# A change to a kernel

A Trainium2 kernel in Tile. Each change is traced through the code before it is run; then its result is given, and at the end why.

## The inputs

From the reference program:

~~~python
D_MODEL = 1024
BATCH = 1
SEQ = 256
DEPTH = 2
SGU_CHUNK = 128
SGU_GROUPS = 4
SGU_WIDTH = 512
SGU_GROUP_W = SGU_WIDTH // SGU_GROUPS
SSM_WIDTH = 512
SSM_GROUP = 16
SSM_GROUPS = SSM_WIDTH // SSM_GROUP
SSM_STATE = 64
DT_MIN = 0.001
DT_MAX = 0.1
ATT_HEADS = 8
HEAD_DIM = 64
ATT_WIDTH = ATT_HEADS * HEAD_DIM
MOBA_BLOCK = 256
MOBA_TOPK = 3
Q_CHUNK = 128
N_BRANCH = 3
IN_COLS = 2 * SGU_WIDTH + SSM_WIDTH + 3 * ATT_WIDTH + N_BRANCH * D_MODEL
D_FF = -(-8 * D_MODEL // (3 * 256)) * 256
DN_ALPHA = (2 * DEPTH) ** 0.25
DN_BETA = (8 * DEPTH) ** -0.25
LN_EPS = 1e-5
NEG_INF = -1e30
kernel_name = "gated_hybrid_gmlp_s5_moba_deepnorm"
~~~

The reference program's inputs, by name, type and shape:

~~~text
x: float32 [1, 256, 1024]
w_in: float32 [2, 1024, 6144]
sgu_ln_g: float32 [2, 512]
sgu_ln_b: float32 [2, 512]
sgu_w: float32 [2, 4, 128, 128]
sgu_b: float32 [2, 4, 128]
ssm_lambda_re: float32 [2, 32, 64]
ssm_lambda_im: float32 [2, 32, 64]
ssm_log_dt: float32 [2, 32]
ssm_b_re: float32 [2, 32, 64, 16]
ssm_b_im: float32 [2, 32, 64, 16]
ssm_c_re: float32 [2, 32, 16, 64]
ssm_c_im: float32 [2, 32, 16, 64]
ssm_d: float32 [2, 512]
glu_w: float32 [2, 512, 512]
glu_b: float32 [2, 512]
w_branch_a: float32 [2, 512, 1024]
w_branch_b: float32 [2, 512, 1024]
w_branch_c: float32 [2, 512, 1024]
w_out: float32 [2, 1024, 1024]
ln1_g: float32 [2, 1024]
ln1_b: float32 [2, 1024]
ffn_w1: float32 [2, 1024, 2816]
ffn_w3: float32 [2, 1024, 2816]
ffn_w2: float32 [2, 2816, 1024]
ln2_g: float32 [2, 1024]
ln2_b: float32 [2, 1024]
~~~

## The kernel

This version passes the check below. Parts that the changes do not touch are left out, as marked.

~~~python
import math
from contextlib import ExitStack
import concourse.bass as bass
import concourse.tile as tile
from concourse import mybir
from concourse._compat import with_exitstack
from concourse.masks import make_identity
F32 = mybir.dt.float32
F32R = mybir.dt.float32r
I32 = mybir.dt.int32
AF = mybir.ActivationFunctionType
OP = mybir.AluOpType
AX = mybir.AxisListType
P = 128
D = 1024
S = 256
DEPTH = 2
KD = D // P
FFT = 22
ALPHA = (2 * DEPTH) ** 0.25
EPS = 1e-5
GC = 0.044715
# ... lines 23 to 31 stand in the diff
    plan = []
    plan += [("in_as", 2560, q) for q in range(4)]
    plan += [("in_as", 1024, q) for q in range(4)]
    plan += [("in_as", 512, q) for q in range(4)]
    plan += [("in_ws", P * m, 0) for m in range(4)]
    plan += [("in_ws", 2048 + P * m, 0) for m in range(4)]
    plan += [("in_ws", 1536 + P * m, 0) for m in range(4)]
    for b in (0, 2):
        if b == 2:
# ... lines 41 to 50 left out
    done = 0
    for i in range(9):
        m = 4 + 2 * i
        plan += [("w1", m, 0), ("w1", m + 1, 0), ("w3", m, 0), ("w3", m + 1, 0)]
        plan += [("w2", kk, 0) for kk in range(done, done + W2_STEP[i])]
        done += W2_STEP[i]
    plan += [("w2", kk, 0) for kk in range(done, FFT)]
# ... lines 58 to 60 left out
class Weights:
    def __init__(self, nc, pool, wts):
        self.nc, self.pool, self.wts = nc, pool, wts
        self.n = DEPTH * NPC
        self.raw, self.split = {}, {}
        self.nr = self.ns = self.at = self.fin = 0
    def load(self, upto):
        while self.nr < min(upto, self.n):
            t = self.pool.tile([P, 1024], F32, tag="raw", name=f"raw{self.nr}", bufs=RAW)
# ... lines 70 to 73 left out
    def parts(self, i):
        return [slice(0, 512), slice(512, 1024)] if i == 0 else [slice(0, 1024)]
    def advance(self):
        nc = self.nc
        while self.ns < min(self.at + LOOK, self.fin + NSP, self.n):
# ... lines 79 to 83 left out
            for p in self.parts(i):
                nc.scalar.activation(hi[:, p], t[:, p], AF.Copy)
                nc.vector.tensor_tensor(lo[:, p], t[:, p], hi[:, p].bitcast(F32), OP.subtract)
            self.split[i] = (hi, lo)
            self.ns += 1
            self.load(i + 1 + RAW)
# ... lines 90 to 94 left out
    def finish(self):
        self.fin += 1
        self.advance()
class Flow:
    def __init__(self):
        self.pos, self.n, self.events = 0.0, 0, []
    def at(self, t, f):
        self.events.append((t, self.n, f))
        self.n += 1
    def after(self, d, f):
        self.at(self.pos + d, f)
    def tick(self, d=0.5):
        self.pos += d
        while True:
            due = [e for e in self.events if e[0] <= self.pos + 1e-9]
            if not due:
                return
            e = min(due, key=lambda e: e[:2])
            self.events.remove(e)
            e[2]()
@with_exitstack
def tile_hybrid_trunk(ctx: ExitStack, tc: tile.TileContext, x, xt, wts, prm, sbc, sgw, sgb, lng, sgl, out):
    nc = tc.nc
    V, A, G, T_ = nc.vector, nc.scalar, nc.gpsimd, nc.tensor
    cp = ctx.enter_context(tc.tile_pool(name="cp", bufs=1))
    wp = ctx.enter_context(tc.tile_pool(name="wp", bufs=1))
    sp = ctx.enter_context(tc.tile_pool(name="sp", bufs=1))
    psum = ctx.enter_context(tc.tile_pool(name="psum", bufs=1, space=bass.MemoryType.PSUM))
    ctx.enter_context(tc.manual_schedule())
    def work(tag, shape=(P, 512), name=None, bufs=2):
        return sp.tile(list(shape), F32, tag=tag, name=name or tag, bufs=bufs)
    banks = list(range(8))
    def bank(name):
        n = banks.pop(0)
        return psum.tile([P, 512], F32, tag=f"b{n}", name=name), lambda: banks.append(n)
# ... lines 130 to 136 stand in the diff
    dist = cp.tile([P, 384], F32, name="dist")
    mhalf = cp.tile([P, 1], F32, name="mhalf")
    xtmp = [sp.tile([P, 1024], F32, tag=n, name=f"xt{t}") for t, n in enumerate(("kT", "qT"))]
    def load_xt(t, h):
        nc.sync.dma_start(xtmp[t][:, 512 * h:512 * h + 512], xt[t][:, 512 * h:512 * h + 512])
    load_xt(0, 0)
    W.load(1)
    load_xt(1, 0)
    nc.sync.dma_start(prs, prm)
    W.load(2)
    load_xt(0, 1)
    load_xt(1, 1)
    W.load(RAW)
    def split_x(src, t, k0, n=4):
        hi = xT[:, 0, k0:k0 + n, t * P:(t + 1) * P]
        A.activation(hi, src, AF.Copy)
        V.tensor_tensor(xT[:, 1, k0:k0 + n, t * P:(t + 1) * P], src, hi.bitcast(F32), OP.subtract)
    def x_first(t, h):
        split_x(xtmp[t].rearrange("p (k s) -> p k s", k=8)[:, 4 * h:4 * h + 4, :], t, 4 * h)
    wz = work("gq", (P, S), name="wz", bufs=3)
    V.memset(wz, 0.0)
    wb, wdone = bank("warm")
    for n in range(17):
        T_.matmul(wb[:, 0:S], wz[:, 0:P].bitcast(F32R), wz.bitcast(F32R), start=True, stop=True, skip_group_check=True)
    wdone()
    make_identity(nc, ident)
    G.iota(dist[:, 0:128], pattern=[[-1, 128]], base=0, channel_multiplier=1, allow_small_or_imprecise_dtypes=True)
    G.iota(dist[:, 128:384], pattern=[[-1, 256]], base=128, channel_multiplier=1, allow_small_or_imprecise_dtypes=True)
    G.affine_select(dist[:, 0:128], dist[:, 0:128], pattern=[[-1, 128]], compare_op=OP.is_ge, fill=BIG,
                    base=0, channel_multiplier=1)
    G.affine_select(dist[:, 128:384], dist[:, 128:384], pattern=[[-1, 256]], compare_op=OP.is_ge, fill=BIG,
                    base=128, channel_multiplier=1)
    G.memset(mhalf, -0.5)
    qsc = cp.tile([P, 4], F32, name="qsc")
    for h in range(8):
        G.memset(qsc[64 * (h % 2):64 * (h % 2) + 64, h // 2:h // 2 + 1], -0.125 * 2.0 ** (h + 1))
    NS = DEPTH * 16
    par = {n: cp.tile([P, NS], F32, name="par_" + n) for n in ("r", "c", "s", "cr", "ci", "r8", "c8", "s8")}
    d_half = cp.tile([P, 4 * DEPTH], F32, name="d_half")
    gb_half = cp.tile([P, 4 * DEPTH], F32, name="gb_half")
    ops = []
    def ssm_params():
        lre, lim, ldt = prs[:, 0:NS], prs[:, NS:2 * NS], prs[:, 2 * NS:3 * NS]
        scr = work("gq", name="scr", bufs=3)
# ... lines 181 to 190 left out
        ta, tb, td, te, dt, th, em, sn, cn, ua, ub = (free.pop() for _ in range(11))
# ... lines 192 to 263 left out
    def run_ops(n):
        for f in ops[:n]:
            f()
        del ops[:n]
    def mm(o, l, r, start, stop):
        T_.matmul(o, l, r, start=start, stop=stop, skip_group_check=True)
# ... lines 270 to 274 left out
    def act_mm(what, lhs, ktiles, evac, name, ev=1.0):
        npc = ktiles // 2
        outs, pcs = [None, None], []
        def go(q, t):
# ... lines 279 to 294 left out
    def act_stationary(what, lhs, ktiles, evac, name="pa", ev=1.0, mid=None):
        go = act_mm(what, lhs, ktiles, evac, name, ev)
# ... lines 297 to 301 left out
    def tile_by_tile(go, hooks={}):
# ... lines 303 to 318 left out
        b, done = bank(name)
# ... lines 320 to 328 left out
        A.activation(q, src, AF.Square, scale=math.sqrt(GC * (4 if half else 1)))
# ... lines 330 to 349 left out
    def ln_half(t, h, ps):
        c = slice(512 * h, 512 * h + 512)
        if h == 0:
            lns[t] = sp.tile([P, 2, 6], F32, tag="bst4", name="bst4", bufs=2)
        V.scalar_tensor_tensor(xres[t][:, c], xres[t][:, c], ALPHA, ps, OP.mult, OP.add)
        V.bn_stats(lns[t][:, h, :], xres[t][:, c])
    def ln_last(t, gb):
# ... lines 357 to 371 left out
        cs = [slice(512 * h, 512 * h + 512) for h in range(2)]
        for c in cs:
            V.scalar_tensor_tensor(y[:, c], y[:, c], mu, gb[0][:, c], OP.subtract, OP.mult)
        for n, c in enumerate(cs):
            V.scalar_tensor_tensor(y[:, c], y[:, c], rs, gb[1][:, c], OP.mult, OP.add)
            (nc.sync, nc.scalar)[n % 2].dma_start(outs[t][:, c], y[:, c])
    def ln_fin(t, gb, store=None):
        y = xres[t]
        mu, rs = rstd_of(lns.pop(t), EPS)
        for h in range(2):
            c = slice(512 * h, 512 * h + 512)
            V.scalar_tensor_tensor(y[:, c], y[:, c], mu, gb[0][:, c], OP.subtract, OP.mult)
            V.scalar_tensor_tensor(y[:, c], y[:, c], rs, gb[1][:, c], OP.mult, OP.add)
            if store is not None:
                nc.sync.dma_start(store[t][:, c], y[:, c])
    def tr4(src, name):
        b, done = bank(name)
        b = b.rearrange("p (k s) -> p k s", k=4)
        for k in range(4):
            T_.transpose(b[:, k, :], src[:, P * k:P * k + P], ident)
        return b, done
    def x_transpose(t, h):
        b, done = tr4(xres[t][:, 512 * h:512 * h + 512], "xtp")
        split_x(b, t, 4 * h)
        done()
    def split(hi, lo, src, scale=None):
        if scale is None:
            A.activation(hi, src, AF.Copy)
            V.tensor_tensor(lo, src, hi.bitcast(F32), OP.subtract)
        else:
            A.activation(hi, src, AF.Copy, scale=scale)
            V.scalar_tensor_tensor(lo, src, scale, hi.bitcast(F32), OP.mult, OP.subtract)
    def bcast(dst, src, n):
        nc.sync.dma_start(dst, bass.AP(tensor=src.tensor, offset=src.offset, ap=[[0, P], [1, n]]))
    def br_tiles(name):
        return [sp.tile([P, 4, S], F32R, tag="br" + s, name=name + s, bufs=2) for s in "hl"]
    def ssm_load(l):
        bst = work("tg", name="bst", bufs=TGB).rearrange("p (c i h) -> p c i h", c=2, i=16)
        nc.sync.dma_start(bst.rearrange("p c i h -> p (c i h)"), sbc[l, 0])
        cst = work("tg", name="cst", bufs=TGB).rearrange("p (c i h) -> p c i h", c=2, i=16)
        nc.sync.dma_start(cst.rearrange("p c i h -> p (c i h)"), sbc[l, 1])
        return bst, cst
    def doubling(E, view, tm, n, m_end):
        todo = []
        def step(m):
            k = min(m, m_end - m)
# ... lines 418 to 424 stand in the diff
            E.tensor_tensor(nw[:, 1], nw[:, 1], u[:, 0], OP.add)
        m = 1
        while m < m_end:
# ... lines 428 to 482 stand in the diff
            b = b.rearrange("p (i c m) -> p i c m", i=2, c=2)
            for k in range(2):
                for i in range(2):
                    T_.transpose(b[:, i, k], o[k][:, i].rearrange("p t c -> p (t c)"), ident)
# ... lines 487 to 497 stand in the diff
            for n in range(16):
# ... lines 499 to 509 stand in the diff
                done()
                for j in range(4):
                    V.scalar_tensor_tensor(kk[:, 0:16, j], diag, d_half[:, 4 * l + j:4 * l + j + 1], kk[:, 0:16, j],
                                           OP.mult, OP.add)
                kd = k_dram.rearrange("h (g r) -> g h r", g=8)
                for g in range(8):
                    nc.sync.dma_start(kd[g], kk[16 * g:16 * g + 16].rearrange("p m j -> p (m j)"))
            after(1.0, f)
# ... lines 518 to 537 stand in the diff
    k_dram = dram.tile([16, 32 * P], F32, name="kd")
    keep = [dram.tile([P, D], F32, name=f"keep{t}") for t in range(2)]
    outs = [out[t * P:(t + 1) * P] for t in range(2)]
    tab = cp.tile([P, 2, 16 * NCH], F32, name="tab")
    tabv = tab.rearrange("p c (i n) -> p c i n", i=16)
    dec = cp.tile([P, 16 * NCH], F32, name="dec")
# ... lines 544 to 550 stand in the diff
    diag = cp.tile([P, 16], F32, name="diag")
    G.memset(lam[:, 0, :, 0:1], 1.0)
    G.memset(lam[:, 1, :, 0:1], 0.0)
# ... lines 554 to 560 stand in the diff
    x_first(1, 0)
    run_ops(8)
    W.at += 1
    W.advance()
    x_first(0, 1)
    run_ops(8)
# ... lines 567 to 573 stand in the diff
        def at(t, f):
            fl.at(base + t, f)
        sg = {}
        def load_sg():
            for n, src in (("g", sgl[l, 0]), ("b", sgl[l, 1]), ("s", sgb[l])):
                sg[n] = work("tg", name="sg_" + n, bufs=TGB)
                bcast(sg[n], src, 512)
            sg["w"] = sp.tile([P, 4, P], F32, tag="wtr", name="wtr")
            nc.sync.dma_start(sg["w"], sgw[l])
            after(2.0, lambda: G.affine_select(sg["w"], sg["w"], pattern=[[0, 4], [1, P]], compare_op=OP.is_ge,
# ... lines 584 to 586 left out
        vt = [sp.tile([P, 512], F32, tag=f"vt{t}", name=f"vt{t}") for t in range(2)]
        def v_evac(t, b, done):
            A.activation(vt[t], b, AF.Copy)
# ... lines 590 to 592 left out
        else:
            tile_by_tile(act_mm("in_as", x_lhs, KD, v_evac, "pv", 0.5),
                         {(3, 0): lambda: x_transpose(1, 0), (4 % 4, 4 // 4): lambda: x_transpose(1, 1)})
        ut = [sp.tile([P, 512], F32, tag="brh", name=f"ut{t}", bufs=2) for t in range(2)]
        def u_evac(t, b, done):
            A.activation(ut[t], b, AF.Copy)
            done()
            after(0.5, lambda: nc.sync.dma_start(u_dram[P * t:P * t + P, :], ut[t]))
        act_stationary("in_as", x_lhs, KD, u_evac, name="pu", ev=0.5)
        def by_chunk(d):
            return d.rearrange("(n t) (g r) -> g n t r", t=LC, g=4)
        xch = []
        def u_load():
            xch.append(sp.tile([P, LC, P], F32, tag="brl", name="xch", bufs=2))
            for g in range(4):
                nc.sync.dma_start(xch[0][32 * g:32 * g + 32], by_chunk(u_dram)[g])
        def u_order():
            x = sp.tile([P, 8, LC, 16], F32, tag="brl", name="xgr", bufs=2)
            for h in range(2):
                A.activation(x[:, 4 * h:4 * h + 4], xch[0][:, :, 64 * h:64 * h + 64]
                             .rearrange("p t (g c) -> p g t c", c=16), AF.Copy)
            xch.append(x)
        def u_turn(h):
            b, done = bank("utp")
            for k in range(4):
                gg = 4 * h + k
                T_.transpose(b[:, P * k:P * k + P], xch[1][:, gg].rearrange("p t c -> p (t c)"), ident)
# ... lines 620 to 625 left out
        ss = {}
        def s_in(h):
            b, done = bank("psi")
            bv = b.rearrange("p (j c m) -> p j c m", j=2, c=2)
            for j2 in range(2):
                for q in range(2):
                    for g in range(4):
                        j = 2 * h + j2
                        qs = slice(64 * q, 64 * q + 64)
                        T_.matmul(bv[32 * g:32 * g + 32, j2, :, qs], uch[:, 4 * q + j, g, :], bch[:, 4 * j + g, :, qs],
                                  start=j2 == 0 and q == 0, stop=True, skip_group_check=True,
                                  tile_position=(0, 32 * g))
            def f():
                s_ = work("sv", (P, 2, 2, P), name="ssb")
                A.activation(s_, bv, AF.Copy)
                done()
                ss["s", h] = s_
            after(0.5, f)
        def s_turn(h):
            s_ = ss.pop(("s", h))
            b, done = bank("pst")
            for k in range(2):
                for j2 in range(2):
                    T_.transpose(b[:, 256 * k + P * j2:256 * k + P * j2 + P], s_[:, j2, k], ident)
            ss["t", h] = b.rearrange("p (c m) -> p c m", c=2), done
        def rotate(src, h):
            a = sp.tile([P, 2, 2, 256], F32, tag="zf", name="rot")
            V.tensor_tensor(a, src.unsqueeze(1).to_broadcast([P, 2, 2, 256]),
                            tab[:, :, 256 * h:256 * h + 256].unsqueeze(2).to_broadcast([P, 2, 2, 256]), OP.mult)
            return a
        def s_demod(h):
            b, done = ss.pop(("t", h))
            a = rotate(b, h)
            done()
            v = ss["v", h] = work("sv", (P, 2, 256), name="vch")
            V.tensor_tensor(v[:, 0], a[:, 0, 0], a[:, 1, 1], OP.add)
            V.tensor_tensor(v[:, 1], a[:, 0, 1], a[:, 1, 0], OP.subtract)
        def s_scan(h, c):
            v = ss["v", h]
            if c == 0:
                ss["w", h] = work("sg", (P, 2, 256), name="wch", bufs=1)
            V.tensor_tensor_scan(ss["w", h][:, c], dec[:, 256 * h:256 * h + 256], v[:, c], 0.0, OP.mult, OP.add)
        def s_mod(h):
            if h == 0:
                for c in range(2):
                    ss["S", c] = sp.tile([P, 16, NCH + 1], F32, tag="ss", name="sst", bufs=2)
                    G.memset(ss["S", c][:, :, 0:1], 0.0)
            a = rotate(ss["w", h], h)
            o = [ss["S", c][:, 8 * h:8 * h + 8, 1:] for c in range(2)]
            av = a.rearrange("p k c (i n) -> p k c i n", i=8)
            V.tensor_tensor(o[0], av[:, 0, 0], av[:, 1, 1], OP.subtract)
            V.tensor_tensor(o[1], av[:, 0, 1], av[:, 1, 0], OP.add)
        def y_own():
            for q in range(2):
                b, done = bank(f"pyc{q}")
                ss["y", q] = b.rearrange("p (t j c) -> p t j c", t=LC, j=4), b, done
                for j in range(4):
                    for g in range(4):
                        T_.matmul(ss["y", q][0][32 * g:32 * g + 32, :, j], uch[:, 4 * q + j, g, :],
                                  tchv[:, 2 * g + q, :, j], start=j == 0, stop=False, skip_group_check=True,
                                  tile_position=(0, 32 * g))
        def y_past(h):
            for j in (2 * h, 2 * h + 1):
                for c in range(2):
                    for g in range(4):
# ... lines 691 to 697 stand in the diff
            for q in range(2):
                _, b, done = ss.pop(("y", q))
                gelu2(zs[:, :, 64 * q:64 * q + 64], b.rearrange("p (t m) -> p t m", t=LC), half=True, done=done)
        def z_store():
            for g in range(4):
                nc.sync.dma_start(by_chunk(z_dram)[g], ss["z"][32 * g:32 * g + 32])
        zt = []
        zf = []
        def z_load():
            for t in range(2):
                ss["zk", t] = work("sv", (P, 512), name="ztk")
                nc.sync.dma_start(ss["zk", t], z_dram[P * t:P * t + P, :])
        def z_turn(t):
            if not zt:
                zt.extend(br_tiles("z"))
                zf.append(sp.tile([P, 4, S], F32, tag="zf", name="zf"))
            b, done = tr4(ss.pop(("zk", t)), "ztp")
            tcs = slice(t * P, t * P + P)
            def f():
                split(zt[0][:, :, tcs], zt[1][:, :, tcs], b)
                A.activation(zf[0][:, :, tcs], b, AF.Copy)
                done()
            after(0.5, f)
        t0 = SSM_AT[l]
        for h in range(2):
            at(t0 + 0.5 * h, lambda h=h: s_in(h))
            at(t0 + 1.5 + 0.5 * h, lambda h=h: s_turn(h))
            at(t0 + 2.5 + 1.5 * h, lambda h=h: s_demod(h))
            for c in range(2):
                at(t0 + 3.0 + 1.5 * h + 0.5 * c, lambda h=h, c=c: s_scan(h, c))
            at(t0 + 4.0 + 1.5 * h, lambda h=h: s_mod(h))
        at(t0 + 6.0, y_own)
        at(t0 + 6.5, lambda: y_past(0))
        at(t0 + 7.0, lambda: y_past(1))
        at(t0 + 7.5, y_gelu)
        at(t0 + 9.5, z_store)
        tz = max(t0 + 11.5, 35.5)
# ... lines 735 to 737 left out
        vv = sp.tile([P, 2, 512], F32, tag="mrg", name="vv", bufs=2)
        def sg_ln(t):
            y = vv[:, t, :]
            st = sp.tile([P, 2, 6], F32, tag="bst", name="bst", bufs=2)
            V.bn_stats(st[:, 0, :], y)
            mu, rs = rstd_of(st[:, 0:1, :], 4 * EPS)
            nm = sp.tile([P, 1], F32, tag="nm", name="nm", bufs=2)
            G.tensor_scalar(nm, mu, rs, -1.0, OP.mult, OP.mult)
# ... lines 746 to 752 stand in the diff
        for m2 in range(2):
            b, done = ws_pair("in_ws", "psu")
            after(0.5, lambda b=b, m2=m2, done=done: gelu2(uu[:, 2 * m2:2 * m2 + 2, :], b, done=done))
        bra = br_tiles("bra")
        def sgu_mix(t, d):
            b, done = bank("pmx")
            b = b.rearrange("p (g t) -> p g t", g=4)
            for g in range(4):
                T_.matmul(b[:, g, :], vv[:, t, P * g:P * g + P], sg["w"][:, g, :], start=True, stop=True,
                          skip_group_check=True)
            def f():
                tm = work("gq", (P, 4, P), name="sgm", bufs=3)
                V.tensor_tensor(tm, b, sg["s"].rearrange("p (g t) -> p g t", g=4), OP.add)
                done()
                tcs = slice(t * P, t * P + P)
                V.scalar_tensor_tensor(tm, uu[:, :, tcs], 0.5, tm, OP.mult, OP.mult)
                after(1.0, lambda: split(bra[0][:, :, tcs], bra[1][:, :, tcs], tm))
            after(d, f)
        at(20.75, lambda: sgu_mix(0, 1.0))
        at(21.25, lambda: sgu_mix(1, 0.5))
        kT = sp.tile([P, 4, S], F32, tag="kT", name="kT")
        qT = None
        for n, sc in enumerate((1.0, 0.125)):
            if n == 1:
                qT = sp.tile([P, 4, S], F32, tag="qT", name="qT")
            for m2 in range(2):
                b, done = ws_pair("in_ws", "pkq")
                dst = (kT, qT)[n][:, 2 * m2:2 * m2 + 2, :]
                sc = 1.0 if n == 0 else qsc[:, 2 * m2:2 * m2 + 2]
                def f(b=b, dst=dst, sc=sc, n=n, done=done):
                    for m in range(2):
                        A.activation(dst[:, m], b[:, m], AF.Copy, scale=1.0 if n == 0 else sc[:, m:m + 1])
                    done()
                after(0.5, f)
        brc = []
        at_s, at_o = {}, {}
        def att_s(h):
            m, o = divmod(h, 2)
            rr = slice(64 * o, 64 * o + 64)
            b, done = bank("pss")
            T_.matmul(b[:, 0:128], qT[rr, m, 0:P], kT[rr, m, 0:P], start=True, stop=True, skip_group_check=True)
# ... lines 794 to 800 stand in the diff
            for i, (c0, c1) in enumerate(((0, 128), (128, 384))):
                V.tensor_tensor_reduce(seg[i], b[:, c0:c1], dist[:, c0:c1], 2.0 ** -(h + 1), 3e38, OP.add, OP.min,
                                       st[:, 0, i:i + 1])
            done()
            for i in range(2):
                A.activation(seg[i], seg[i], AF.Exp, bias=st[:, 0, i:i + 1], scale=-1.0, accum_out=st[:, 1, i:i + 1])
            at_s[h] = sc, st, seg
        def att_norm(h):
            sc, st, seg = at_s[h]
            V.reciprocal(st[:, 2], st[:, 1])
            for i in range(2):
                A.activation(seg[i], seg[i], AF.Copy, scale=st[:, 2, i:i + 1])
        def att_t(h):
            sc = at_s.pop(h)[0]
# ... lines 815 to 821 stand in the diff
        def att_v(h):
            m, o = divmod(h, 2)
            pt = at_s.pop(h)
            if o == 0:
                at_o[m] = pvy[:, 0:S]
            po = at_o[m][64 * o:64 * o + 64]
            hc = slice(64 * h, 64 * h + 64)
            tp = (0, 64 * o)
            T_.matmul(po[:, 0:256], vt[0][:, hc], pt[:, 0:256], start=True, stop=False, skip_group_check=True,
                      tile_position=tp)
            T_.matmul(po[:, 128:256], vt[1][:, hc], pt[:, 256:384], start=False, stop=True, skip_group_check=True,
                      tile_position=tp)
            if o == 1:
                if not brc:
                    brc.extend(br_tiles("brc"))
                after(0.5, lambda: split(brc[0][:, m, :], brc[1][:, m, :], at_o[m][:, 0:S]))
        for h in range(8):
            t0 = ATT_AT + ATT_STEP * h
            at(t0, lambda h=h: att_s(h))
            at(t0 + 1.0, lambda h=h: att_max(h))
            at(t0 + 2.25, lambda h=h: att_norm(h))
            at(t0 + 4.0, lambda h=h: att_t(h))
            at(t0 + 5.25, lambda h=h: att_v(h))
        def load_x():
            for t in range(2):
                xres[t] = sp.tile([P, D], F32, tag=("kT", "qT")[t], name=f"xres{t}")
                nc.sync.dma_start(xres[t], x[t] if l == 0 else keep[t])
        at(ATT_AT + ATT_STEP * 7 + 8, load_x)
        merged = []
        def gates(c, mid=None):
            tg = [None, None]
            def evac(t, b, done):
                tg[t] = work("tg", name=f"tg{t}", bufs=TGB)
                A.activation(tg[t], b, AF.Tanh, scale=0.5)
                done()
            act_stationary("in_as", x_lhs, KD, evac, "pg", 2.0, mid)
            return tg
        def merge(t, c, tg, ps, done, first):
            cc = slice(512 * c, 512 * c + 512)
            if first:
                V.scalar_tensor_tensor(merged[t][:, cc], tg, 1.0, ps, OP.add, OP.mult)
                done()
# ... lines 864 to 870 stand in the diff
            if n == 1:
                tgb = [gates(0)]
            for c in range(2):
                tg = gates(c)
                if n == c == 0:
                    merged = [sp.tile([P, D], F32, tag="mrg", name=f"mg{t}", bufs=2) for t in range(2)]
                act_stationary("br" + b, br_lhs(br), 4,
                               lambda t, ps, done, c=c, tg=tg, n=n: merge(t, c, tg[t], ps, done, n == 0), "pb", 1.5)
        brb = br_tiles("brb")
        def glu_evac(b, m2):
            t = work("gq", (P, 2, S), name="gl", bufs=3)
            for m in range(2):
                mi = 2 * m2 + m
                A.activation(t[:, m], b[:, m], AF.Tanh, scale=0.5, bias=gb_half[:, 4 * l + mi:4 * l + mi + 1])
            mc = slice(2 * m2, 2 * m2 + 2)
            V.scalar_tensor_tensor(t, t, 1.0, zf[0][:, mc, :], OP.add, OP.mult)
            split(brb[0][:, mc, :], brb[1][:, mc, :], t, 0.5)
        def glu():
            for m2 in range(2):
                h_, l_ = W.get("glu")
                b, done = bank("pglu")
                b = b.rearrange("p (m s) -> p m s", m=2)
                for m in range(2):
                    for k in range(4):
                        c0 = (4 * m + k) * P
                        mm3(b[:, m, :], h_[:, c0:c0 + P], l_[:, c0:c0 + P], zt[0][:, k, :], zt[1][:, k, :],
                            k == 0, k == 3, False)
                    if m == 1:
                        W.finish()
                        after(0.5, lambda b=b, m2=m2, done=done: (glu_evac(b, m2), done()))
                    tick()
        tgb.append(gates(1, glu))
        def m_transpose(t, h):
            b, done = tr4(merged[t][:, 512 * h:512 * h + 512], "mtp")
            ks, tcs = slice(4 * h, 4 * h + 4), slice(t * P, t * P + P)
# ... lines 906 to 909 left out
        def branch_b(t, c):
            o, done = bank(f"pbb{t}{c}")
            for q in range(2):
                if t == 0:
                    pcs.append(W.get("brb"))
# ... lines 915 to 932 left out
        def load_gb(gb, n):
            for i in range(2):
                gb.append(sp.tile([P, D], F32, tag="mrg", name=f"ln{n}{i}", bufs=2))
# ... lines 936 to 940 left out
        def out_evac(c):
            def evac(t, b, done):
                ln_half(t, c, b)
# ... lines 944 to 948 left out
        tile_by_tile(act_mm("out", x_lhs, KD, out_evac(1), "po", (0.0, 1.0)),
                     {(3, 1): lambda: x_transpose(0, 0)})
        x_transpose(0, 1)
        gb2 = []
        def swi(o, p1, done1, p3, done3, then):
            t = work("sg", name="swt", bufs=1)
            if len(p1.shape) == 3:
                t = t.rearrange("p (a b) -> p a b", a=p1.shape[1])
            A.activation(t, p1, AF.Tanh, scale=0.5)
            def f():
                V.scalar_tensor_tensor(t, t, 1.0, p1, OP.add, OP.mult)
                done1()
                V.tensor_tensor(o, t, p3, OP.mult)
                done3()
                after(0.5, then)
            after(0.5, f)
# ... lines 965 to 968 left out
        p1 = {}
        def h_first(t, *p3):
            hh = work("sv", name="hh", bufs=2)
            def tr():
                b, done = tr4(hh, "htp")
                tcs = slice(t * P, t * P + P)
                after(0.5, lambda: (split(h0[0][:, :, tcs], h0[1][:, :, tcs], b, 0.5), done()))
# ... lines 976 to 991 stand in the diff
                a2[t, c] = bank(f"f{t}{c}")
            tiles, i = hT[kk]
            cs = slice(512 * c, 512 * c + 512)
            mm3(a2[t, c][0], pc[0][:, cs], pc[1][:, cs], tiles[0][:, i, t * P:(t + 1) * P],
                tiles[1][:, i, t * P:(t + 1) * P], kk == 0, kk == FFT - 1, True)
        done = 0
        for i in range(9):
# ... lines 999 to 1001 left out
            hh = work("sv", (P, 2, S), name="hh2", bufs=2)
            s = slice(2 * (i % 2), 2 * (i % 2) + 2)
            after(0.5, lambda hh=hh, pp=pp, hc=hc, s=s: swi(
# ... lines 1005 to 1007 left out
            for _ in range(W2_STEP[i]):
                pc = W.get("w2")
                for t in range(2):
                    for c in range(2):
                        w2_part(done, t, c, pc)
                    if t == 1:
                        W.finish()
                    tick()
                done += 1
# ... lines 1017 to 1029 stand in the diff
                x_transpose(0, h)
        tick(1.0)
        fl.pos = base + NPC
    assert not fl.events
_ARGS = ["x", "xt", "wts", "prm", "sbc", "sgw", "sgb", "lng", "sgl"]
def layout(inp):
    import numpy as np
    a = {k: np.asarray(v) for k, v in inp.items()}
# ... lines 1038 to 1042 left out
    wts = np.empty((DEPTH * NPC, P, 1024), f)
# ... lines 1044 to 1048 left out
    for l in range(DEPTH):
# ... lines 1050 to 1069 left out
    def pairs(z):
        z = z.reshape((DEPTH, 4, 2, 4, 64) + z.shape[3:])
        z = z.transpose((2, 4, 0, 3, 1) + tuple(range(5, z.ndim)))
        return z.reshape((P, DEPTH, 16) + z.shape[5:])
    def states(z):
        return pairs(z).reshape(P, DEPTH * 16)
    def chans(z):
        return z.reshape(DEPTH, 4, P).transpose(2, 0, 1).reshape(P, DEPTH * 4)
    dd = a["ssm_d"].reshape(DEPTH, 4, 2, 4, 16).transpose(1, 2, 4, 0, 3).reshape(P, DEPTH * 4)
# ... lines 1079 to 1083 left out
    r["sbc"] = np.ascontiguousarray(np.stack([b, c], 1).transpose(2, 1, 0, 3, 4, 5).reshape(DEPTH, 2, P, 512))
    r["sgw"] = np.ascontiguousarray(a["sgu_w"].transpose(0, 3, 1, 2))
    r["sgb"] = np.ascontiguousarray(a["sgu_b"].reshape(DEPTH, 512))
    r["lng"] = np.ascontiguousarray(np.stack(
        [np.stack([a["ln1_g"], a["ln1_b"]], 1), np.stack([a["ln2_g"], a["ln2_b"]], 1)], 1))
    r["sgl"] = np.ascontiguousarray(np.stack([a["sgu_ln_g"], a["sgu_ln_b"]], 1))
    return r
def kernel(**inputs):
    import concourse.bacc as _bacc
# ... lines 1093 to 1099 stand in the diff
        v = data[name]
        arrays[f"in_{name}_dram"] = v
        args.append(nc.dram_tensor(f"in_{name}_dram", v.shape, _mybir.dt.from_np(v.dtype), kind="ExternalInput").ap())
    args.append(nc.dram_tensor("out_0_dram", (S, D), _mybir.dt.float32, kind="ExternalOutput").ap())
    with _tile.TileContext(nc) as tc:
        tile_hybrid_trunk(tc, *args)
    r = _run(nc, [arrays], core_ids=[0])
    return r.results[0]["out_0_dram"].reshape(1, S, D)
~~~

## The check

Each version is built for the chip and then run in the instruction-level simulator with its race detector on. The run must end, and the outputs must be finite and agree with the reference within bounds. A version can fail by a data race, a semaphore race, a deadlock, NaN or inf, wrong values, a read of memory that it has not written, or a refusal by the build. The simulator fills memory that was never written with NaN and refuses most reads of bytes that still belong to an earlier tile. Tile gives a tile its slot at its first write; tiles of one tag take their slots in the order in which the code first writes them, while other ready work may be reordered; a deadlock over slots is found when the kernel is built. The race detector takes semaphore waits and drains, with what follows from them, as order. Queue order serves between TensorE's matmuls and transposes, except in the row-tile case below; on another engine it does not order a compute instruction's write after an earlier compute instruction's read, whatever the distance. It also counts as data races, when nothing orders them, two engines on one PSUM bank and 32-partition quadrant, reads included; two matmuls from different row tiles of one tiling mode into one bank and quadrant; and two Pool instructions in which different Q7 cores both read or both write the same 16 partitions, the cores being counted from each operand's start partition. A wait on an engine's compute instruction covers its earlier compute instructions. Most reads of SBUF or PSUM bytes last written under another tensor's name are refused, padding included.

## Change 1, to the kernel above

~~~diff
--- before.py
+++ after.py
@@ -23,9 +23,9 @@
 GS = math.sqrt(2.0 / math.pi)
 BIG = 2.56e32
 LC, NCH = 8, 32
-SSM_AT = (32.0, 16.5)
-W2_STEP = (3, 2, 2, 2, 2, 2, 2, 2, 1)
-RAW, NSP, LOOK = 4, 6, 4
+SSM_AT = (38.0, 17.0)
+W2_STEP = (3, 2, 2, 2, 2, 2, 2, 1, 2)
+RAW, NSP, LOOK = 3, 7, 4
 TGB = 5
 ATT_AT, ATT_STEP = 24.5, 1.85
 def piece_plan():
@@ -130,7 +130,7 @@
     W = Weights(nc, wp, wts)
     fl = Flow()
     tick, after = fl.tick, fl.after
-    prs = sp.tile([P, 56 * DEPTH], F32, tag="as", name="prs", bufs=3)
+    prs = sp.tile([P, 56 * DEPTH], F32, tag="as", name="prs", bufs=2)
     xT = cp.tile([P, 2, KD, S], F32R, name="xT")
     xres = [None, None]
     ident = cp.tile([P, P], F32, name="ident")
@@ -418,7 +418,8 @@
             cm = view[:, 0:1, :, m - 1:m].to_broadcast([P, 2, n, k])
             sm = view[:, 1:2, :, m - 1:m].to_broadcast([P, 2, n, k])
             nw = view[:, :, :, m:m + k]
-            u = tm[:, :n * 2 * k].rearrange("p (c i t) -> p c i t", i=n, c=2)
+            t = work("gq", (P, 512), name="tmt", bufs=3) if tm is None else tm
+            u = t[:, :n * 2 * k].rearrange("p (c i t) -> p c i t", i=n, c=2)
             E.tensor_tensor(u, view[:, :, :, 0:k], sm, OP.mult)
             E.tensor_tensor(nw, view[:, :, :, 0:k], cm, OP.mult)
             E.tensor_tensor(nw[:, 0], nw[:, 0], u[:, 1], OP.subtract)
@@ -428,55 +429,58 @@
             todo.append(lambda m=m: step(m))
             m *= 2
         return todo
-    def ssm_prep(l, at, E, t0, d, lag, c0, dc, lt):
+    def ssm_prep(l, at, t0, tb, c0, dc, b0, db, lag, lt):
         lc = slice(16 * l, 16 * l + 16)
         bst, cst = ssm_load(l)
         st = {}
         def scale_c():
             for c, f in enumerate((0.5, -0.5)):
-                A.activation(cst[:, c], cst[:, c], AF.Copy, scale=f)
-        def bbar():
-            bu = st["bu"] = work("tg", (P, 2, 16, 16), name="bu", bufs=TGB)
-            bq = work("gq", (P, 2, 16, 16), name="bq", bufs=3)
+                A.activation(cch[c][:, :, 0:16], cst[:, c], AF.Copy, scale=f)
+        def bbar(c):
+            if c == 0:
+                st["bu"] = work("tg", (P, 2, 16, 16), name="bu", bufs=TGB)
+            bu, bq = st["bu"], work("gq", (P, 2, 16, 16), name="bq", bufs=3)
             bc = {n: par[n][:, lc].unsqueeze(2).to_broadcast([P, 16, 16]) for n in ("cr", "ci")}
-            for c in range(2):
-                G.tensor_tensor(bq[:, 0], bst[:, 0], bc["cr" if c == 0 else "ci"], OP.mult)
-                G.tensor_tensor(bq[:, 1], bst[:, 1], bc["ci" if c == 0 else "cr"], OP.mult)
-                G.tensor_tensor(bu[:, c], bq[:, 0], bq[:, 1], OP.subtract if c == 0 else OP.add)
-            bb = st["bb"] = sp.tile([P, 2, 16, 32], F32, tag="zf", name="bb")
-            G.memset(bb, 0.0)
-            for q in range(2):
-                pr = slice(64 * q, 64 * q + 64)
-                A.activation(bb[pr, :, :, 16 * q:16 * q + 16], bu[pr], AF.Copy)
+            V.tensor_tensor(bq[:, 0], bst[:, 0], bc["cr" if c == 0 else "ci"], OP.mult)
+            V.tensor_tensor(bq[:, 1], bst[:, 1], bc["ci" if c == 0 else "cr"], OP.mult)
+            V.tensor_tensor(bu[:, c], bq[:, 0], bq[:, 1], OP.subtract if c == 0 else OP.add)
+            if c == 1:
+                bb = st["bb"] = sp.tile([P, 2, 16, 32], F32, tag="zf", name="bb")
+                G.memset(bb, 0.0)
+                for q in range(2):
+                    pr = slice(64 * q, 64 * q + 64)
+                    A.activation(bb[pr, :, :, 16 * q:16 * q + 16], bu[pr], AF.Copy)
         def tables():
-            tm = work("gq", (P, 512), name="tm", bufs=3)
+            tm = work("as", (P, 288), name="tml", bufs=2)
             todo = []
             for c, n in enumerate(("c", "s")):
                 todo.append(lambda c=c, n=n: V.tensor_tensor(lam[:, c, :, 1:2], par[n][:, lc].unsqueeze(2),
                                                              par["r"][:, lc].unsqueeze(2), OP.mult))
             todo += doubling(V, lam[:, :, :, 1:9], tm, 16, 8)
+            return todo
+        def frame():
+            todo = []
             for c, n in enumerate(("c8", "s8")):
                 todo.append(lambda c=c, n=n: V.tensor_copy(tabv[:, c, :, 0:1], par[n][:, lc].unsqueeze(2)))
-            todo += doubling(V, tabv, tm, 16, NCH)
+            todo += doubling(V, tabv, None, 16, NCH)
             todo.append(lambda: V.tensor_copy(decv[:, :, 1:], par["r8"][:, lc].unsqueeze(2)
                                               .to_broadcast([P, 16, NCH - 1])))
             return todo
-        def cmul(eng, o_re, o_im, x_re, x_im, y_re, y_im, tm, conj):
-            return [lambda: (eng.tensor_tensor(o_re, x_re, y_re, OP.mult), eng.tensor_tensor(tm, x_im, y_im, OP.mult)),
-                    lambda: (eng.tensor_tensor(o_re, o_re, tm, OP.add if conj else OP.subtract),
-                             eng.tensor_tensor(o_im, x_im, y_re, OP.mult)),
-                    lambda: (eng.tensor_tensor(tm, x_re, y_im, OP.mult),
-                             eng.tensor_tensor(o_im, o_im, tm, OP.subtract if conj else OP.add))]
+        def cmul(o_re, o_im, x_re, x_im, y_re, y_im, tm, conj):
+            return [lambda: (V.tensor_tensor(o_re, x_re, y_re, OP.mult), V.tensor_tensor(tm, x_im, y_im, OP.mult)),
+                    lambda: (V.tensor_tensor(o_re, o_re, tm, OP.add if conj else OP.subtract),
+                             V.tensor_tensor(o_im, x_im, y_re, OP.mult)),
+                    lambda: (V.tensor_tensor(tm, x_re, y_im, OP.mult),
+                             V.tensor_tensor(o_im, o_im, tm, OP.subtract if conj else OP.add))]
         def b_chunk(c):
             ii = slice(2 * c, 2 * c + 2)
             bt = sp.tile([P, 2, 2, LC, 16], F32, tag="ss", name="bct", bufs=2)
-            o = [bt[:, k] for k in range(2)]
-            tm = work("gq", (P, 2, LC, 16), name="tm", bufs=3)
+            o = st["bct", c] = [bt[:, k] for k in range(2)]
+            tm = work("sv", (P, 2, LC, 16), name="tmb")
             x = [st["bu"][:, k, ii].unsqueeze(2).to_broadcast([P, 2, LC, 16]) for k in range(2)]
             y = [lam[:, k, ii, LC - 1::-1].unsqueeze(3).to_broadcast([P, 2, LC, 16]) for k in range(2)]
-            for f in cmul(G, o[0], o[1], x[0], x[1], y[0], y[1], tm, False):
-                f()
-            st["bct", c] = o
+            for n, f in enumerate(cmul(o[0], o[1], x[0], x[1], y[0], y[1], tm, False)):
+                after(db / 3 * n, f)
         def b_transpose(c):
             o = st.pop(("bct", c))
             b, done = bank("btp")
@@ -487,11 +491,11 @@
             after(0.5, lambda: (A.activation(bch[:, 2 * c:2 * c + 2], b, AF.Copy), done()))
         def c_chunk(c):
             ii = slice(4 * c, 4 * c + 4)
-            tm = work("gq", (P, 4, LC, 16), name="tm", bufs=3)
-            x = [cst[:, k, ii].unsqueeze(2).to_broadcast([P, 4, LC, 16]) for k in range(2)]
+            tm = work("gq", (P, 4, LC, 16), name="tmc", bufs=3)
+            x = [cch[k][:, ii, 0:16].unsqueeze(2).to_broadcast([P, 4, LC, 16]) for k in range(2)]
             y = [lam[:, k, ii, 1:LC + 1].unsqueeze(3).to_broadcast([P, 4, LC, 16]) for k in range(2)]
-            o = [cch[k][:, ii].rearrange("p i (t c) -> p i t c", c=16) for k in range(2)]
-            for n, f in enumerate(cmul(E, o[0], o[1], x[0], x[1], y[0], y[1], tm, True)):
+            o = [cch[k][:, ii, 16:].rearrange("p i (t c) -> p i t c", c=16) for k in range(2)]
+            for n, f in enumerate(cmul(o[0], o[1], x[0], x[1], y[0], y[1], tm, True)):
                 after(dc / 3 * n, f)
         def response():
             b, done = bank("kch")
@@ -499,11 +503,8 @@
                 j, g = divmod(n, 4)
                 o = b[32 * g:32 * g + 32, P * j:P * j + P]
                 for k in range(2):
-                    for part in range(2):
-                        r = cch[k][:, n, 0:112] if part else cst[:, k, n, :]
-                        oo = o[:, 16:128] if part else o[:, 0:16]
-                        T_.matmul(oo, st["bb"][:, k, n, :], r, start=j == 0 and k == 0 and part == 0,
-                                  stop=k == 1, skip_group_check=True, tile_position=(0, 32 * g))
+                    T_.matmul(o, st["bb"][:, k, n, :], cch[k][:, n, 0:P], start=j == 0 and k == 0, stop=k == 1,
+                              skip_group_check=True, tile_position=(0, 32 * g))
             def f():
                 kk = work("gq", (P, P, 4), name="kk", bufs=3)
                 A.activation(kk, b.rearrange("p (j m) -> p m j", j=4), AF.Copy)
@@ -518,20 +519,22 @@
         def response_load(t):
             nc.sync.dma_start(tch[16 * t:16 * t + 16, :, 64 * t:4 * P],
                               k_dram.rearrange("h (g m) -> h g m", g=8)[:, :, 0:4 * P - 64 * t])
-        at(t0, scale_c)
-        at(t0, bbar)
-        tb = tables()
-        for n, f in enumerate(tb):
-            at(t0 + 0.125 * n if n < 14 else t0 + 3.0 + 0.5 * n, f)
+        at(t0 - 1.5, scale_c)
+        for n, f in enumerate(tables()):
+            at(t0 + 0.25 * n, f)
+        for n, f in enumerate(frame()):
+            at(tb + 1.25 * n, f)
+        for c in range(4):
+            at(c0 + dc * c, lambda c=c: c_chunk(c))
+        for c in range(2):
+            at(c0 + dc * c + 0.5 * dc, lambda c=c: bbar(c))
         for c in range(8):
-            at(t0 + 2.0 + d * c, lambda c=c: b_chunk(c))
-            at(t0 + 2.0 + d * c + lag, lambda c=c: b_transpose(c))
-        for c in range(4):
-            at(t0 + c0 + dc * c, lambda c=c: c_chunk(c))
-        t1 = t0 + c0 + 4 * dc + 1.0
+            at(b0 + db * c, lambda c=c: b_chunk(c))
+            at(b0 + db * c + lag, lambda c=c: b_transpose(c))
+        t1 = c0 + 4 * dc + 1.5
         at(t1, response)
         for t in range(LC):
-            at(t1 + 3.0 + lt * t, lambda t=t: response_load(t))
+            at(t1 + 3.5 + lt * t, lambda t=t: response_load(t))
     dram = ctx.enter_context(tc.tile_pool(name="dram", bufs=1, space=bass.MemoryType.DRAM))
     u_dram = dram.tile([S, 512], F32, name="ud")
     z_dram = dram.tile([S, 512], F32, name="zd")
@@ -544,7 +547,7 @@
     decv = dec.rearrange("p (i n) -> p i n", i=16)
     lam = cp.tile([P, 2, 16, LC + 1], F32, name="lam")
     bch = cp.tile([P, 16, 2, P], F32, name="bch")
-    cch = [cp.tile([P, 16, P], F32, name="cch" + s) for s in "ri"]
+    cch = [cp.tile([P, 16, P + 16], F32, name="cch" + s) for s in "ri"]
     tch = cp.tile([P, 8, 4 * P], F32, name="tch")
     tchv = tch.rearrange("p g (m j) -> p g m j", j=4)
     uch = cp.tile([P, 8, 4, NCH], F32, name="uch")
@@ -554,7 +557,7 @@
     G.memset(decv[:, :, 0:1], 0.0)
     G.memset(tch, 0.0)
     V.tensor_reduce(diag, ident.rearrange("p (b c) -> p c b", c=16), AX.X, OP.add)
-    ssm_prep(0, lambda t, f: fl.at(t, f), V, 8.0, 2.25, 4.25, 6.0, 3.0, 0.75)
+    ssm_prep(0, lambda t, f: fl.at(t, f), 10.5, 24.0, 12.5, 2.25, 22.0, 1.6, 3.0, 0.75)
     x_first(0, 0)
     W.at = 1 - LOOK
     W.advance()
@@ -567,7 +570,7 @@
     x_first(1, 1)
     W.at = 0
     for i in range(20):
-        fl.at(0.5 * i, lambda: run_ops(6))
+        fl.at(0.5 * i, lambda: run_ops(5))
     for l in range(DEPTH):
         base = float(l * NPC)
         fl.pos = base
@@ -691,7 +694,7 @@
                         for q in range(2):
                             qs = slice(64 * q, 64 * q + 64)
                             T_.matmul(ss["y", q][0][32 * g:32 * g + 32, :, j],
-                                      ss["S", c][qs, 4 * j + g, 0:NCH], cch[c][qs, 4 * j + g, :], start=False,
+                                      ss["S", c][qs, 4 * j + g, 0:NCH], cch[c][qs, 4 * j + g, 16:], start=False,
                                       stop=c == 1, skip_group_check=True, tile_position=(64 * q, 32 * g))
         def y_gelu():
             zs = ss["z"] = sp.tile([P, LC, P], F32, tag="zf", name="zs")
@@ -746,7 +749,7 @@
             def f():
                 A.activation(y, y, AF.Identity, bias=nm, scale=rs)
                 after(0.5, lambda: V.tensor_tensor(y, y, sg["g"], OP.mult))
-                after(1.0, lambda: G.tensor_tensor(y, y, sg["b"], OP.add))
+                after(1.0, lambda: V.tensor_tensor(y, y, sg["b"], OP.add))
             after(2.0, f)
         act_stationary("in_as", x_lhs, KD, lambda t, b, done: gelu2(vv[:, t, :], b, then=lambda: sg_ln(t), done=done), ev=1.0)
         uu = sp.tile([P, 4, S], F32, tag="mrg", name="uu", bufs=2)
@@ -794,7 +797,7 @@
             T_.matmul(b[:, 128:384], qT[rr, m, P:S], kT[rr, m, :], start=True, stop=True, skip_group_check=True)
             at_s[h] = b, done
         def att_max(h):
-            sc = work("as", (P, 384), bufs=3)
+            sc = work("as", (P, 384), bufs=2)
             st = sp.tile([P, 3, 2], F32, tag="ast", name="ast", bufs=3 + 1)
             seg = [sc[:, 0:128], sc[:, 128:384]]
             b, done = at_s[h]
@@ -815,7 +818,7 @@
             b, done = bank("ppt")
             for i in range(3):
                 T_.transpose(b[:, P * i:P * i + P], sc[:, P * i:P * i + P], ident)
-            pt = work("at", (P, 384), bufs=3)
+            pt = work("at", (P, 384), bufs=2)
             A.activation(pt, b[:, 0:384], AF.Copy)
             done()
             at_s[h] = pt
@@ -864,7 +867,7 @@
             else:
                 V.scalar_tensor_tensor(tg, tg, 1.0, ps, OP.add, OP.mult)
                 done()
-                G.tensor_tensor(merged[t][:, cc], merged[t][:, cc], tg, OP.add)
+                V.tensor_tensor(merged[t][:, cc], merged[t][:, cc], tg, OP.add)
         def br_lhs(br):
             return lambda part, k, t: br[part][:, k, t * P:(t + 1) * P]
         for n, (b, br) in enumerate((("a", bra), ("c", brc))):
@@ -976,16 +979,16 @@
             swi(hh, *p1[t], *p3, lambda: after(1.0, tr))
         go1 = act_mm("w1as", x_lhs, KD, lambda t, *b: p1.__setitem__(t, b), "p1", 0.0)
         go3 = act_mm("w3as", x_lhs, KD, h_first, "p3", 1.5)
-        for n, (go, q, t) in enumerate([(go1, q, 0) for q in range(4)] + [(go3, q, 0) for q in range(2)] +
-                                       [(go1, q, 1) for q in range(4)] + [(go3, q, 0) for q in range(2, 4)] +
+        for n, (go, q, t) in enumerate([(go1, q, 0) for q in range(4)] + [(go3, 0, 0)] +
+                                       [(go1, q, 1) for q in range(4)] + [(go3, q, 0) for q in range(1, 4)] +
                                        [(go3, q, 1) for q in range(4)]):
-            if n in (5, 6):
-                x_transpose(1, int(n == 6))
+            if n in (4, 5):
+                x_transpose(1, n - 4)
             go(q, t)
         after(1.0, lambda: load_gb(gb2, 1))
         if l + 1 < DEPTH:
             pos0 = fl.pos
-            after(6.0, lambda: ssm_prep(l + 1, lambda t, f: fl.at(pos0 + t, f), G, 8.0, 2.75, 5.25, 24.0, 2.5, 1.0))
+            after(2.0, lambda: ssm_prep(l + 1, lambda t, f: fl.at(pos0 + t, f), 6.0, 8.0, 8.0, 3.0, 22.0, 3.0, 4.5, 1.5))
         a2 = {}
         def w2_part(kk, t, c, pc):
             if kk == 0:
@@ -1017,13 +1020,16 @@
         last = [W.get("w2") for _ in range(done, FFT)]
         end = l == DEPTH - 1
         for t in range(2):
-            for c in range(2):
-                for n, kk in enumerate(range(done, FFT)):
-                    w2_part(kk, t, c, last[n])
-                    if t == c == 1:
-                        W.finish()
-                    tick(0.25)
-                after(0.25, lambda t=t, c=c: (ln_half(t, c, a2[t, c][0]), a2[t, c][1]()))
+            order = [(c, n) for c in range(2) for n in range(FFT - done)]
+            if t == 1 and not end:
+                order = [(c, n) for n in range(FFT - done) for c in range(2)]
+            for c, n in order:
+                w2_part(done + n, t, c, last[n])
+                if t == c == 1:
+                    W.finish()
+                tick(0.25)
+                if n == FFT - done - 1:
+                    after(0.25, lambda t=t, c=c: (ln_half(t, c, a2[t, c][0]), a2[t, c][1]()))
             after(0.25, lambda t=t: ln_last(t, gb2) if end else ln_fin(t, gb2, keep))
         if l < DEPTH - 1:
             for h in range(2):
@@ -1093,7 +1099,7 @@
     import concourse.tile as _tile
     from concourse import mybir as _mybir
     from concourse.bass_utils import run_bass_kernel_spmd as _run
-    nc = _bacc.Bacc("TRN2", target_bir_lowering=False, num_devices=1, dynamic_dma_scratch_size=1024)
+    nc = _bacc.Bacc("TRN2", target_bir_lowering=False, num_devices=1, dynamic_dma_scratch_size=512)
     data = layout(inputs)
     arrays, args = {}, []
     for name in _ARGS:
~~~

### Trace

1. The hunks in order.
 - Constants: SSM_AT, W2_STEP, RAW 4→3, NSP 6→7.
 - prs: tag "as" 3→2 bufs.
 - doubling: a None `tm` takes a fresh "gq" tile per step.
 - ssm_prep: scaled C goes into `cch[c][:, :, 0:16]`; bbar is halved and on V; tables/frame are split; b_chunk scratch moves to "sv".
 - c_chunk and response use the widened cch.
 - Schedule: new event times.
 - cch is 144 columns wide.
 - The layer-0 ssm_prep call; run_ops(6)→(5).
 - y_past reads `16:`.
 - sg bias add moves from G to V.
 - "as" and "at" go to 2 bufs.
 - merged add moves to V.
 - FFN first-part order and x_transpose points.
 - Layer-1 prep times.
 - Last-w2 order.
 - DMA scratch 1024→512.

2. W2_STEP: 3+6·2+1+2 = 18, as before, so FFT − done = 4 last pieces and the plan length is unchanged. Could fewer steps at i=7 hold an h tile too long? Printed slices `2 * (i % 2)` fill a 4-row tile per two i: k 12–15 at i=4,5; 16–19 at i=6,7; 20–21 at i=8. After i=7, 3+12+1 = 16 parts are emitted, so k 0..15 have been read. If the tiles rotate over two slots, the i=8 tile needs the one of 12–15, whose last reader, k=15, precedes it. It closes with no spare part.

3. Raw and split. `self.load(i + 1 + RAW)` follows the split of piece i and loads index i+3, which takes the slot piece i has just left. The split loop is bounded by `self.fin + NSP` = fin+7. The new FFN order holds go1 0–3 and go3 0, five pieces, before any finishes; 5 < 7. The four `last` pieces also fit. Piece first-use order stays w1as 0–3, w3as 0–3. Closed.

4. "as" with two slots. prs is read by ops no later than 9.5. tml is first written by the third table entry, at 11.0, and last by the fifth, at 11.5. Its largest u is 16·2·4 = 128 ≤ 288 columns. Attention head h holds sc from +1.0 (att_max) to +4.0 (att_t). Head h+2 starts at 2·1.85+1.0 = 4.7, after that read, and events run in time order. "at": pt is written at +4.0 and read at +5.25; h+2 writes at +7.7. No cyclic wait.

5. "gq", "sv", "ss".
 - gq: each tmt and bq dies inside one event. tmc lives 2·dc/3 (1.5 in layer 0, 2.0 in layer 1) against spacing 2.25 and 3.0. The long-lived table tile has left this tag, so pressure falls. Two sgm tiles around 22–23 meet no tmc, since c_chunk(3) ends near 21; kk comes at 23.5.
 - sv: tmb lives about 1.07 of each 1.6 in layer 0, ending near 34.3, before s_in at 38. In layer 1 it lives 2.0 of 3.0 beside hh2, which spans its first write to its split half a unit later and returns only every five to seven units. That is two live, two slots.
 - ss: bct(c) is read by transposes at +3.0, and bct(c+2) comes at +3.2; in layer 1, 4.5 against 6.0. Transposes sort first even inside one tick. The last layer-0 transpose is at 36.2; sst starts at 42.

6. "tg", five slots: bst, cst, three sg tiles, then bu. cst's last read is now scale_c at 9.0, while bu is first written at 12.5+1.125. bst is still read by bbar(1), but cst's slot is in the free pool. bu ends near 34.3. Two gate tiles beside it fit, and the retained `tgb` pair starts at piece 36. Closed.

7. New cch contents. scale_c writes columns 0:16 of all 16 n at 9.0. c_chunk writes `16:` = 128 columns = 8·16 from powers 1..8. response reads 0:P: C, then powers 1..7, the same 16+112 columns as the two old parts. y_past reads `16:`, 128 columns, the old cch. In response, `start=j == 0 and k == 0` clears the bank in quadrant g once; other j columns find clear bits and overwrite, then k=1 adds. That is the zero-region rule in the Trainium skill's PSUM page. Widths and signs agree.

8. Producers before consumers, layer 0: lam complete at 11.5, c_chunk from 12.5; bu complete at 15.9, b_chunk from 22; bch complete near 37, s_in at 38; response at 23 with bb ready; tab/dec by 24+1.25·7 = 32.75, s_demod at 40.5; tch by 31.75, y_own at 44. Layer 1: pos0 is about 78 of 136 pieces. bch ends by about 126.5, tch near 113.5, and s_in is at 136+17. The zf slot: bb is read at 23, rot comes after 40. z_load moves from 43.5 to 49.5; glu starts at 54. The z_turn offsets are on left-out lines 735–737, so a 4.5-unit margin remains unproven.

9. run_ops: 8+8+20·5 = 116 in place of 136. The passing code ran bbar and the table start at 8.0, ahead of that tick's ops, with 16+16·6 = 112 done, so r, c, s, cr, ci lie within 112. Whether c8, s8, r8, d_half, gb_half lie within 116 rests on lines 192–263, left out. No shortfall is shown.

10. PSUM banks. Could moving btp into attention empty the eight-bank list? A gate pair plus a branch pair overlap only about 1.5 units at a time. At tick 28.5: two pg, one pb (its second comes after the tick), pvy, pss, btp, ppt = 7. At 30.5: one pg, two pb, pvy, pss, btp, ppt = 7. At 41.5: three pg, pvy, one pst, ppt = 6. At 44–45.5: four, plus two y, plus at most pvy. Closed, assuming pvy is one bank.

11. FFN reorder: x_transpose(1,0) now precedes n=4 and (1,1) precedes n=5, the first go1 with t=1. Both halves exist before use. Is xres[1] normalised by then? The `out` evac for t=1 is at +0.5; n=4 is at +2.0, against +2.5 before. ln_fin's delay is on lines 944–948, left out; a delay of up to 1.0 is safe.

12. Last w2: t=1 before the final layer runs n-major, c inner. Each (t,c) still accumulates n in order into its own bank; finish comes once per n at c=1. ln_half(1,0), then ln_half(1,1), then ln_fin keep their event order, and tick(1.0) flushes them. x_transpose(0,h) needs only t=0.

13. Space, bytes per partition. cp: xT 16384, bch 16384, cch 18432, tch 16384, tab 4096, uch 4096, dec 2048, dist 1536, lam 1152, par 1024, ident 512, small 192 = 82240. wp: 3·4096+7·8192 = 69632. sp: as 3072, at 3072, kT+qT 8192, gq 6144, sv 4096, sg 2048, tg 10240, br 16384, wtr 2048, vt 4096, zf 4096, ss 4224, mrg 8192, small 448 = 76352. The sum is 228224 against about 228,700 with the scratch at 512. That leaves about 500 for rstd_of temporaries on left-out lines. It fits on the tiles counted, and the scratch cut is what makes room. No printed DMA issues from GpSimd, so the smaller scratch starves nothing.

14. V replacing G on the merge, sg bias and SSM products uses SBUF operands of full partitions, legal for VectorE; Tile places the waits. y_past's row tiles are unchanged.

15. No certain fault emerged. Residual risks, in order: the space margin of about 500 bytes, hidden op count, hidden ln_fin delay. The riskiest new access is response reading `cch[k][:, n, 0:P]`, closed by scale_c's write to columns 0:16 and c_chunk's to `16:`. The forecast is a pass.

Verdict before the run: it passes the check (chance of passing: 77 in 100).

### Result

The version passed the check.

## Why change 1 passed

A near version deadlocked:

~~~text
DeadlockException: Deadlock detected!
Tile raw21_669 (needed by I-670, InstDMACopy from kernel.py::71) is waiting for a slot of tag 'raw' of pool 'wp' (bufs=3); all of that tag's slots are held by raw18_526, raw19_564, raw20_607.
Tile bu_646 (needed by I-650, InstTensorTensor from kernel.py::447) is waiting for a slot of tag 'tg' of pool 'sp' (bufs=4); all of that tag's slots are held by bst_162, sg_b_550, sg_g_548, sg_s_552.
If the tiles on a line above must be live at the same time, raise bufs= for their tag or give some of them another tag.
  line 1111, in kernel: with _tile.TileContext(nc) as tc:
~~~

From that version to this one:

~~~diff
--- before.py
+++ after.py
@@ -27,5 +27,5 @@
 W2_STEP = (3, 2, 2, 2, 2, 2, 2, 1, 2)
 RAW, NSP, LOOK = 3, 7, 4
-TGB = 4
+TGB = 5
 ATT_AT, ATT_STEP = 24.5, 1.85
 def piece_plan():
@@ -131,5 +131,5 @@
     fl = Flow()
     tick, after = fl.tick, fl.after
-    prs = sp.tile([P, 56 * DEPTH], F32, tag="as", name="prs", bufs=3)
+    prs = sp.tile([P, 56 * DEPTH], F32, tag="as", name="prs", bufs=2)
     xT = cp.tile([P, 2, KD, S], F32R, name="xT")
     xres = [None, None]
@@ -440,6 +440,5 @@
             if c == 0:
                 st["bu"] = work("tg", (P, 2, 16, 16), name="bu", bufs=TGB)
-                st["bq"] = work("gq", (P, 2, 16, 16), name="bq", bufs=3)
-            bu, bq = st["bu"], st["bq"]
+            bu, bq = st["bu"], work("gq", (P, 2, 16, 16), name="bq", bufs=3)
             bc = {n: par[n][:, lc].unsqueeze(2).to_broadcast([P, 16, 16]) for n in ("cr", "ci")}
             V.tensor_tensor(bq[:, 0], bst[:, 0], bc["cr" if c == 0 else "ci"], OP.mult)
@@ -453,5 +452,5 @@
                     A.activation(bb[pr, :, :, 16 * q:16 * q + 16], bu[pr], AF.Copy)
         def tables():
-            tm = work("as", (P, 288), name="tml", bufs=3)
+            tm = work("as", (P, 288), name="tml", bufs=2)
             todo = []
             for c, n in enumerate(("c", "s")):
@@ -799,5 +798,5 @@
             at_s[h] = b, done
         def att_max(h):
-            sc = work("as", (P, 384), bufs=3)
+            sc = work("as", (P, 384), bufs=2)
             st = sp.tile([P, 3, 2], F32, tag="ast", name="ast", bufs=3 + 1)
             seg = [sc[:, 0:128], sc[:, 128:384]]
@@ -1101,5 +1100,5 @@
     from concourse import mybir as _mybir
     from concourse.bass_utils import run_bass_kernel_spmd as _run
-    nc = _bacc.Bacc("TRN2", target_bir_lowering=False, num_devices=1, dynamic_dma_scratch_size=1024)
+    nc = _bacc.Bacc("TRN2", target_bir_lowering=False, num_devices=1, dynamic_dma_scratch_size=512)
     data = layout(inputs)
     arrays, args = {}, []
~~~

The place most easily broken is tag "tg". In the new prep, `st["bu"] = work("tg", (P, 2, 16, 16), name="bu", bufs=TGB)` is first written in bbar(0), at 12.5 + 1.125, while bst is still needed by bbar(1) and the three tiles of `load_sg` occupy slots. That makes five tiles live together: bst, sg_g, sg_b, sg_s and bu. cst is already free, because `A.activation(cch[c][:, :, 0:16], cst[:, c], AF.Copy, scale=f)` was its last read. `TGB = 5` gives bu the fifth slot.

The near version has `TGB = 4`. Its message names exactly this: bu_646 waits for 'tg' (bufs=4), held by bst_162, sg_b_550, sg_g_548, sg_s_552. bst is still to be read by bbar(1), which comes after bu's first write; the sg tiles are released only by SGU work issued later. The raw21_669 line is likely a consequence: the pieces ahead cannot be consumed once the order stalls.

The rule, from the message and Tile's slot handling: a tag needs as many slots as tiles live at once. Of the other differing lines, "as" at two and the scratch at 512 likely pay for the extra 2048 bytes; that is not stated by the run. bbar also takes a fresh bq in each call; its tag, "gq", is not in the message.

On a chip. No chip run of this version is shown, and a pass in the simulator leaves that open.

The trace in hindsight. Step 6 decided it: it counts bst, three sg tiles and bu against five slots and notes cst free. A detail is wrong, without effect on the forecast. Step 5 puts kk at 23.5, but response runs at 23.0 and queues its f with `after(1.0, f)`, so kk comes at 24.0. Step 9 puts s within the first 112 ops; the old table entry that read s stood at 8.125, after the ops of 8.0, so that entry alone shows only 118 for s. Step 13's sum recounts: 82240 + 69632 + 76352 = 228224, about 500 under about 228,700; it leaves out the rstd_of temporaries, and the pass settles that the rest fits. The pass also settles the doubts of steps 8, 9 and 11 (z_turn offsets, op count, ln_fin delay), which rested on left-out lines, as step 10 rested on an assumed one-bank pvy. Step 15 ranked space first and did not name "tg" as the riskiest place.

To carry over. When a prep step is moved later so that a tile's first write falls among another phase's tiles of the same tag, count the tiles live at that write, including inputs whose last read comes after it, against the tag's bufs.
